# A change to a kernel

A Trainium2 kernel in raw Bass. Each change is traced through the code before it is run; then its result is given, and at the end why.

## The inputs

From the reference program:

~~~python
D_MODEL = 1024
BATCH = 1
SEQ = 512
DEPTH = 2
HEAD_DIM = 64
MOBA_HEADS = 8
MOBA_BLOCK = 256
MOBA_TOPK = 3
MOBA_QCHUNK = 16
DIFF_HEADS = 4
DIFF_HEAD_DIM = 64
DIL_HEADS = 8
DIL_CONFIGS = ((128, 1), (512, 4), (2048, 16))
DIL_BLOCK = 128
MLA_HEADS = 4
MLA_Q_RANK = 256
MLA_KV_RANK = 128
MLA_NOPE_DIM = 128
MLA_ROPE_DIM = 64
MLA_V_DIM = 128
ROPE_THETA = 10000.0
Q_BLOCK = 128
REL_BUCKETS = 32
REL_MAX_DIST = 1024
N_BIAS_HEADS = MOBA_HEADS + DIFF_HEADS + DIL_HEADS
D_FF = 2816
CONV_WIDTH = 3
EPS = 1e-6
NEG = -1e30
N_EVEN = (DEPTH + 1) // 2
N_ODD = DEPTH // 2
MOBA_W = MOBA_HEADS * HEAD_DIM
DIFF_QK_W = DIFF_HEADS * 2 * DIFF_HEAD_DIM
DIFF_V_W = DIFF_HEADS * 2 * DIFF_HEAD_DIM
EVEN_IN_SPLIT = (MOBA_W, MOBA_W, MOBA_W, DIFF_QK_W, DIFF_QK_W, DIFF_V_W)
EVEN_IN = sum(EVEN_IN_SPLIT)
EVEN_MIX = MOBA_W + DIFF_V_W
DIL_W = DIL_HEADS * HEAD_DIM
ODD_IN_SPLIT = (DIL_W, DIL_W, DIL_W, MLA_Q_RANK, MLA_KV_RANK, MLA_ROPE_DIM)
ODD_IN = sum(ODD_IN_SPLIT)
def setup_inputs(seed=0):
    out = dict(first_inputs(seed))
    for name, value in second_inputs(seed + 1).items():
        if name != "x":
            out[name + "_2"] = value
    return out
def setup_inputs(seed=0):
    import zlib
    import numpy as np
    out = dict(_drawn_inputs(seed))
    spreads = {}
    factors = {'diff_lambda': 4.474,
     'diff_subln': 2.765,
     'odd_norm1': 7.144,
     'mla_q_norm': 8.0,
     'mla_kv_norm': 8.0,
     'ffn_conv_b': 3.023,
     'qk_norm_q_2': 7.352,
     'qk_norm_k_2': 6.979,
     'conv_b_2': 4.908}
    for name, (base, spread) in spreads.items():
        noise = np.random.default_rng([zlib.crc32(name.encode()), seed]).standard_normal(out[name].shape)
        drawn = base * np.exp(spread * noise) if base else spread * noise
        out[name] = __import__('jax').numpy.asarray(drawn.astype(out[name].dtype))
    for name, factor in factors.items():
        out[name] = (out[name] * factor).astype(out[name].dtype)
    return out
~~~

## The kernel

This version passes the check below. Parts that the changes do not touch are left out, as marked.

~~~python
from contextlib import ExitStack
import math
import numpy as np
import concourse.bass as bass
from concourse import mybir
F = mybir.dt.float32
FR = mybir.dt.float32r
ALU = mybir.AluOpType
ACT = mybir.ActivationFunctionType
S = 512
P = 128
DT = 8
# ... lines 13 to 16 left out
STRIP = 14 * 64
# ... lines 18 to 33 left out
    at, n = {}, 0
    for name, k in COLS1 + COLS2:
        at[name] = n
# ... lines 37 to 39 left out
CAT, CPER, NCOLS = column_starts()
STRIP_PARTS = {"causal": 4, "diff": 4, "na": 2}
def counts(kind, seg=None, fin=0, mix=0):
    c = dict(e=SEGMENTS[seg][0] if seg else 0, a=0, b=0, u=0, g=0, v=0, n=fin, s=0, h=0, x=0, z=0,
             m=0, d=fin, r=0, st=0, df=0, pl=0)
    if kind == "x_in":
        c.update(s=1 + DT, h=DT)
    elif kind == "v":
        c.update(v=1)
# ... lines 49 to 55 stand in the diff
        c.update(a=8, b=8, u=16, g=4, d=4 * UNIT_LINKS[kind])
    elif kind == "mla_cq":
        c.update(a=1, b=1, d=fin)
    elif kind == "mla_kv":
        c.update(a=1, b=1, d=2)
    elif kind == "norm_small":
        c.update(d=1)
    elif kind == "norm_post":
        c.update(s=1 + DT, h=DT, x=DT, d=fin + DT)
    elif kind == "norm_final":
        c.update(s=1 + DT, h=DT, x=DT)
    elif kind == "out":
        c.update(a=4, b=4, s=1 + DT, h=0 if mix else DT)
    elif kind == "up1":
        c.update(a=FT, b=FT, z=FT, d=fin + FT * 2)
    elif kind == "up2":
        c.update(a=FT, b=FT, z=FT, d=fin + FT * 5)
    elif kind == "merge":
        c.update(a=24, b=24, m=8, d=4 * 2)
    elif kind == "axial_kv":
        c.update(b=3, v=1, d=fin + TURN_LINKS, r=1)
    elif kind == "pool":
        c.update(a=5, pl=4, d=(1 + 2 + 3 + 4) + 4 * 2)
# ... lines 79 to 81 left out
UNIT_LINKS = {"causal": 8, "na": 8 + 2, "diff": 8 + 4 + 1 + 3, "axial": 8, "mla": 4 + 1}
# ... lines 83 to 87 left out
Y_TURN = {"moba": (15, 23, 28, 36), "diff": (15, 23, 30, 38)}
Y_TURN["dil"] = Y_TURN["na"] = Y_TURN["moba"]
TURN = dict(scale=3, square=4, sum=5, root=5, cosine=6, rotate=7, turn=9)
PHASES1 = [
    ("x_in", counts("x_in")),
    ("moba_q0", counts("q0", "moba_q0")), ("moba_v", counts("v", "moba_v", fin=1)), ("moba", counts("causal", "moba_qk")),
    ("diff_q0", counts("q0", "diff_q0")), ("diff_v", counts("v", "diff_v")), ("diff", counts("diff", "diff_qk")),
# ... lines 95 to 104 left out
PHASES2 = [
    ("axial_kv", counts("axial_kv", "axial_kv", fin=1)), ("pool", counts("pool", "pool")),
    ("axial", counts("axial", "axial_q")),
    ("na_q0", counts("q0", "na_q0")), ("na_v", counts("v", "na_v")), ("na", counts("na", "na_qk")),
# ... lines 109 to 115 left out
    at, now = {}, {k: 0 for k in KEYS}
    for name, c in PHASES1 + PHASES2:
        at[name] = dict(now)
# ... lines 119 to 135 left out
def build(nc, x_in, weights, consts, cols_in, lam_in, rel_in, rpb_in, strips_rel, strips_na, out):
    with ExitStack() as ctx:
        def sb(name, shape, dt=F, stack=None):
            return (stack or ctx).enter_context(nc.sbuf_tensor(name, shape, dt))
        def sem(name):
            return ctx.enter_context(nc.semaphore(name))
# ... lines 142 to 166 left out
        probsT = [sb(f"probsT{i}", [P, S], F, inner) for i in range(2)]
        y_tok = [sb(f"y_tok{i}", [P, QT, P], F, inner) for i in range(2)]
        strip = [sb(f"strip{i}", [P, STRIP], F, inner) for i in range(2)]
        inner.close()
        region.close()
        region = ExitStack()
        squares = sb("squares", [P, DT, S], F, region)
        region.close()
        fence = sb("fence", [P, 2 * FT * S])
# ... lines 176 to 182 stand in the diff
        ident = sb("ident", [P, P])
        ones = sb("ones", [P, P])
        onesblk = sb("onesblk", [P, P])
        perm = [sb(f"perm{i}", [P, P]) for i in range(2)]
        rope = sb("rope", [P, 2, S])
        causal = sb("causal", [P, S])
        zero = sb("zero", [P, 1])
        namask = sb("namask", [P, 64])
        edge = sb("edge", [P, 4 * 16])
# ... lines 192 to 195 left out
        mn, den, rden, lrd, ss, rs4 = (stats[:, 8 * i:8 * i + 8] for i in range(6))
        held = stats[:, 58:59], stats[:, 59:60]
        rq_root = stats[:, 100:108]
        rq = stats[:, 108:116]
        rsT = stats[:, 96:100]
        neglam = stats[:, 48:49]
        lam2 = stats[:, 49:51]
        lame = stats[:, 51:53]
        rel_sb = y_tok[0][0:32, 0, 0:20]
# ... lines 205 to 210 stand in the diff
        key_rope = tmp[4]
        PA, PB, S0, S1, T0, T1, O0, O1 = (
            ctx.enter_context(nc.psum_tensor(n, [P, S], F))
            for n in ("PA", "PB", "S0", "S1", "T0", "T1", "O0", "O1"))
        SB, TB, OB = (S0, S1), (T0, T1), (O0, O1)
        GATE, VALUE, GELU, PROD = S0, S1, T0, T1
        const_in, table_in = sem("const_in"), sem("table_in")
        x_arrived = [sem(f"x_arrived{j}") for j in range(DT // 2)]
        skew_out = [sem(f"skew_out{i}") for i in range(3)]
        rope_in, rope_free = sem("rope_in"), sem("rope_free")
        raw_in = [sem("raw_in0"), sem("raw_in1")]
        w_head, w_split, entry_done = sem("w_head"), sem("w_split"), sem("entry_done")
        pa_taken, pb_taken = sem("pa_taken"), sem("pb_taken")
        s_ready, s_taken, p_ready = sem("s_ready"), sem("s_taken"), sem("p_ready")
# ... lines 225 to 231 stand in the diff
        diag_ready, spread_ready = sem("diag_ready"), sem("spread_ready")
        sm_sq, sm_ss, sm_std, sm_f, sm_hi, sm_split = (
            sem(n) for n in ("sm_sq", "sm_ss", "sm_std", "sm_f", "sm_hi", "sm_split"))
        hh_ready, h_ready, x_post = sem("hh_ready"), sem("h_ready"), sem("x_post")
        gate_f = sem("gate_f")
        gelu_ready, act_f, act_hi, act_split = sem("gelu_ready"), sem("act_f"), sem("act_hi"), sem("act_split")
        m_f, m_hi, m_split, gate_ready, gate_done = sem("m_f"), sem("m_hi"), sem("m_split"), sem("gate_ready"), sem("gate_done")
        dvc = sem("dve_chain")
        yn_ss, yn_std, y_normed = sem("yn_ss"), sem("yn_std"), sem("y_normed")
        ax_sq, ax_ss, ax_n, ax_rot, ax_done = (sem(n) for n in ("ax_sq", "ax_ss", "ax_n", "ax_rot", "ax_done"))
        qn_ready, kn_ready, qr_ready, qr_raw, qr_rot, qr_done = (
            sem(n) for n in ("qn_ready", "kn_ready", "qr_ready", "qr_raw", "qr_rot", "qr_done"))
        kr_rot, kr_done = sem("kr_rot"), sem("kr_done")
        pool_f, pool_hi, pool_split, pool_out, pool_yhi = (
            sem(n) for n in ("pool_f", "pool_hi", "pool_split", "pool_out", "pool_yhi"))
        lam_dot, lam_exp, u_ready, u_done = sem("lam_dot"), sem("lam_exp"), sem("u_ready"), sem("u_done")
        stored = sem("stored")
# ... lines 249 to 253 left out
        def _(sp):
            def entry_pair(name, b, base, i):
                width = SEGMENTS[name][1]
                for s in range(2):
                    sp.wait_ge(w_split, b["e"] + 2 * i + s + 1)
                    sp.dma_start(raw[s][:, 0:width], flat(weights[name][bass.ds(base + 2 * i + s, 1)])
                                 ).then_inc(raw_in[s], 16)
            def entries(name, b, layer=None, first=0):
                count = SEGMENTS[name][0]
                base = 0 if layer is None else layer * count
                if first < count // 2:
                    with sp.Fori(first, count // 2) as i:
# ... lines 266 to 286 stand in the diff
                    for s in range(2):
                        strips(name, i, layer, s, b)
                if name == "moba_qk":
                    sp.wait_ge(skew_out[0], 16)
                if name == "diff_qk":
                    sp.wait_ge(skew_out[1], 16)
                group_strips(0)
                entry_pair(name, b, base, 0)
# ... lines 295 to 301 left out
            def skew(dst, src, semaphore):
                sp.dma_start(dst, src.rearrange("h (c n) -> h c n", c=1).to_broadcast(dst.shape)).then_inc(semaphore, 16)
# ... lines 304 to 306 left out
            sp.dma_start(rope[:, :, :], consts["rope_mla"]).then_inc(rope_in, 16)
            entries("diff_v", here("diff_v"))
            groups("diff_qk", here("diff"), "out0")
# ... lines 310 to 317 left out
            sp.wait_ge(rope_free, 1)
            sp.dma_start(rope[:, :, :], consts["rope_axial"]).then_inc(rope_in, 16)
            sp.wait_ge(skew_out[2], 16)
            with sp.Fori(0, LAYERS2) as layer:
# ... lines 322 to 326 left out
                groups("na_qk", here("na", layer), "merge", layer)
# ... lines 328 to 330 left out
            for j in range(DT):
                sp.wait_ge(x_post, START["norm_final"]["x"] + LAYERS2 * PER["x"] + j + 1)
                sp.dma_start(out[j * P:j * P + P, :], x[:, j, :]).then_inc(stored, 16)
            sp.wait_ge(stored, 16 * DT)
        @block.gpsimd
        def _(pool):
            nc.gpsimd.memset(zero[:, :], 0.0).then_inc(w_split, 1)
            nc.gpsimd.memset(one[:, :], 1.0).then_inc(w_split, 1)
            def split(name, b):
                count, width = SEGMENTS[name]
                with pool.Fori(0, count // 2) as i:
                    for s in range(2):
# ... lines 343 to 345 left out
                        nc.gpsimd.tensor_tensor(zero[:, :], zero[:, :], zero[:, :], ALU.add)
# ... lines 347 to 356 left out
        def _(pe):
            mm = nc.tensor.matmul
            def three(dst, wslices, rhs, first, last):
                h_, l_ = wslices
                rh, rl = rhs
                mm(dst, h_, rh, start=first, stop=False)
                mm(dst, h_, rl, start=False, stop=False)
                return mm(dst, l_, rh, start=False, stop=last)
# ... lines 365 to 381 left out
            def stat(b, spread_now=True):
                pe.wait_ge(acc_done, b["s"])
                pe.wait_ge(o_taken, b["u"] + 2)
                for t in range(QT):
                    last = mm(O1[:, 2 * t:2 * t + 2], acc[:, t * P:t * P + P], ones[:, 0:2], start=True, stop=True)
# ... lines 387 to 389 left out
            def spread(b):
                pe.wait_ge(diag_ready, b["n"] + 1)
                mm(O0[:, :], ones[:, :], acc[:, :], start=True, stop=True).then_inc(spread_ready, 1)
            def stat_small(at, srcs):
                for j in range(srcs):
                    pe.wait_ge(sm_sq, at + j + 1)
                    last = mm(O0[:, :], ones[:, :], tmp[j % 2][:, :], start=(j == 0), stop=(j == srcs - 1))
                last.then_inc(sm_ss, 1)
            def v_projection(b, y_in_banks=False, between=()):
                pe.wait_ge(s_taken, b["u"] + 2)
# ... lines 400 to 403 left out
                for e in range(4):
                    pe.wait_ge(w_split, b["e"] + e + 3)
                    s = e % 2
                    for kk in range(2):
                        k = 2 * e + kk
                        pe.wait_ge(h_ready, b["h"] - DT + k + 1)
                        for t in range(QT):
                            c = slice(t * P, t * P + P)
                            W = wh[s][:, kk * S:kk * S + S], wl[s][:, kk * S:kk * S + S]
                            mm(banks[t][:, :], hh[:, k, c], W[0], start=(k == 0), stop=False)
                            mm(banks[t][:, :], hh[:, k, c], W[1], start=False, stop=False)
                            last = mm(banks[t][:, :], hl[:, k, c], W[0], start=False, stop=(k == DT - 1))
# ... lines 416 to 420 left out
            def attend(b, n, kind, vcols, dv, wide_q=False, ahead=None, plan=None):
                u, g = b["u"], b["g"]
                for t in range(n + 3):
                    if t < n:
                        head, qt = t // 4, t % 4
                        L = S if kind == "axial" else (qt + 1) * P
                        pe.wait_ge(s_taken, u + t + 1)
                        if wide_q:
                            mm(SB[t % 2][:, 0:L], q_sb[:, qt * P:qt * P + P], k_sb[:, 0:L], start=True, stop=False)
                            mm(SB[t % 2][:, 0:L], qr_sb[:, qt * P:qt * P + P], key_rope[:, 0:L], start=False,
                               stop=True).then_inc(s_ready, 1)
                        else:
                            r = slice(64 * head, 64 * head + 64)
                            mm(SB[t % 2][:, 0:L], q_sb[r, qt * P:qt * P + P], k_sb[r, 0:L], start=True,
                               stop=True).then_inc(s_ready, 1)
# ... lines 436 to 439 left out
                    tt = t - 2
                    if 0 <= tt < n:
                        L = S if kind == "axial" else (tt % 4 + 1) * P
                        pe.wait_ge(p_ready, u + tt + 3)
                        pe.wait_ge(pt_copied, u + tt + 1)
                        if tt < 2:
                            pe.wait_ge(y_split, 2 * g + 1)
                        transposed(tt, L).then_inc(pt_ready, 1)
                    tv = t - 3
                    if 0 <= tv < n:
                        L = S if kind == "axial" else (tv % 4 + 1) * P
                        pe.wait_ge(pt_copied, u + tv + 3)
                        pe.wait_ge(o_taken, u + tv + 1)
                        weighted(tv, L, dv, lambda k: vcols(tv // 4, k)).then_inc(o_ready, 1)
# ... lines 454 to 456 left out
                for half in range(2):
                    for qt in (2 * half, 2 * half + 1):
                        last = nc.tensor.transpose(TB[half][:, qt % 2 * P:qt % 2 * P + P], y_tok[0][:, qt, :], ident[:, :])
                    last.then_inc(yt_ready, 1)
            def transposed(t, L):
                for k in range(L // P):
                    last = nc.tensor.transpose(TB[t % 2][:, k * P:k * P + P], probs[t % 2][:, k * P:k * P + P], ident[:, :])
                return last
            def weighted(t, L, dv, values):
                for k in range(L // P):
                    last = mm(OB[t % 2][:, 0:dv], probsT[t % 2][:, k * P:k * P + P], values(k), start=(k == 0),
                              stop=(k == L // P - 1))
                return last
            def qk_part(b, lo, hi, h_from=None):
                for j in range(lo, hi):
                    s, k = j // DT, j % DT
                    bank, taken, at = ((PA, pa_taken, b["a"]), (PB, pb_taken, b["b"]))[s]
# ... lines 474 to 487 left out
            def attention(b, b0, kind, last_parts=(), last_plan=()):
                u = b["u"]
                full = kind == "na"
                turns = Y_TURN[kind]
                end = turns[3]
                parts = sum((qk_parts({**b, **{n: b[n] + m * g for n, m in (("e", 2), ("a", 1), ("b", 1))}},
                                      2 * (b["g"] + max(g - 1, 0)) + 1)
                             for g in range(3)), []) + list(last_parts)
                slots = FILL * 3 + list(last_plan)
# ... lines 497 to 518 stand in the diff
                        part()
                    tt = t - 2
                    if 0 <= tt < 32:
                        if tt < 2:
                            pe.wait_ge(v_copied, 4 * b["v"] - 1 + tt)
                        pe.wait_ge(p_ready, u + tt + 3)
                        pe.wait_ge(pt_copied, u + tt + 1)
                        transposed(tt, span(tt)).then_inc(pt_ready, 1)
                    tv = t - 3
                    if 0 <= tv < 32:
                        if tv == 0:
# ... lines 530 to 536 stand in the diff
                            c = g * P + head * 64
                            weighted(tv, span(tv), 64, lambda k: V[:, k, c:c + 64]).then_inc(o_ready, 1)
            def y_turn(b, g, kind):
                if kind == "diff":
                    pe.wait_ge(y_normed, b["df"] + g + 1)
                else:
                    pe.wait_ge(o_taken, b["u"] + 8 * g + 8 + 2)
                if g < 3:
                    pe.wait_ge(pb_taken, b["b"] + min(g + 2, 3) + 1)
                for qt in range(QT):
                    last = nc.tensor.transpose((PB if g < 3 else O0)[:, qt * P:qt * P + P], y_tok[g % 2][:, qt, :],
                                               ident[:, :])
                last.then_inc(yt_ready, 2)
            def q_part(b, lo, hi):
                for k in range(lo, hi):
                    s = k // 4
                    if k == 0:
                        pe.wait_ge(pa_taken, b["a"] + 1)
# ... lines 555 to 559 left out
            def k_sum(bb, r_):
                pe.wait_ge(pb_taken, bb + 1)
                pe.wait_ge(ax_sq, r_ + 1)
                mm(PB[:, :], onesblk[:, :], tmp[3][:, :], start=True, stop=True).then_inc(ax_ss, 1)
            def q_sum(bb, r_):
                pe.wait_ge(pb_taken, bb + 1)
                pe.wait_ge(ax_sq, r_ + 1)
                for t in range(QT):
                    last = mm(PB[:, 2 * t:2 * t + 2], tmp[3][:, t * P:t * P + P],
                              onesblk[:, :].rearrange("p (h d) -> p h d", h=2)[:, :, 0], start=True, stop=True)
                last.then_inc(ax_ss, 1)
            def turn_rotate(bb, r_, src):
                pe.wait_ge(pb_taken, bb + 2)
                pe.wait_ge(ax_n, r_ + 1)
                mm(PB[:, :], perm[1][:, :], src[:, :], start=True, stop=True).then_inc(ax_rot, 1)
# ... lines 575 to 584 left out
            def mla(b):
                with pe.Fori(0, 2) as i:
                    for hd in range(2):
# ... lines 588 to 590 left out
                        pe.wait_ge(pa_taken, bi["a"] + 1)
# ... lines 592 to 595 left out
                        pe.wait_ge(pa_taken, bi["a"] + 2)
# ... lines 597 to 600 left out
                        mm(O0[:, :], perm[0][:, :], tmp[2][:, :], start=True, stop=True).then_inc(qr_rot, 1)
                        pe.wait_ge(pb_taken, bi["b"] + 2)
                        for t in range(QT):
                            c = slice(t * P, t * P + P)
                            W = wsl(hd, 0, P, 640)
                            mm(PB[:, c], yh[:, 10, c], W[0], start=True, stop=False)
                            mm(PB[:, c], yh[:, 10, c], W[1], start=False, stop=False)
                            last = mm(PB[:, c], yl[:, 10, c], W[0], start=False, stop=True)
                        last.then_inc(entry_done, 1)
                        pe.wait_ge(pa_taken, bi["a"] + 3)
# ... lines 611 to 613 left out
            def out_tiles(b, rhs, split_sem, split_at, per_tile, first=0):
                with pe.Fori(first, 4) as i:
                    pe.wait_ge(split_sem, split_at - per_tile)
                    pe.wait_ge(pa_taken, b["a"] + i + 1)
# ... lines 618 to 620 left out
            def out_part(b, s, k):
                bank, taken, at = ((PA, pa_taken, b["a"]), (PB, pb_taken, b["b"]))[s]
# ... lines 623 to 629 left out
            def up(b):
                def gate_and_value(i, h_from=None):
                    pe.wait_ge(pa_taken, b["a"] + i + 1)
# ... lines 633 to 639 left out
            def down(b):
                with pe.Fori(0, 4) as i:
                    for j, (bank, taken, key) in enumerate(((PA, pa_taken, "a"), (PB, pb_taken, "b"))):
# ... lines 643 to 651 left out
            def gate_part(b, k):
                if k == 0:
                    pe.wait_ge(pa_taken, b["a"] + 1)
# ... lines 655 to 665 left out
            def merge(b):
                def tiles(i, first):
                    for q in range(first, 6):
                        n = q % 3
                        pe.wait_ge(pa_taken, b["a"] + 6 * i + q + 1)
# ... lines 671 to 678 left out
            def axial_kv(b):
                pe.wait_ge(pb_taken, b["b"] + 1)
                pe.wait_ge(s_taken, b["u"] + 2)
                pe.wait_ge(pt_copied, b["u"] + 2)
                pe.wait_ge(y_split, 2 * b["g"] + 1)
                for k in range(DT):
# ... lines 685 to 688 left out
                    for t, bank in enumerate((S0, S1, T0, T1)):
                        c = slice(t * P, t * P + P)
                        mm(bank[:, 0:P], hh[:, k, c], W[0], start=(k == 0), stop=False)
                        mm(bank[:, 0:P], hh[:, k, c], W[1], start=False, stop=False)
                        mm(bank[:, 0:P], hl[:, k, c], W[0], start=False, stop=(k == DT - 1))
# ... lines 694 to 697 left out
            def pool_tiles(b, kv, ax):
                def pool_u(g):
                    pe.wait_ge(pa_taken, b["a"] + g + 1)
# ... lines 701 to 704 left out
                pe.wait_ge(pa_taken, b["a"] + 5)
# ... lines 706 to 712 left out
            def low_tiles(b, h_from=None):
                for s, (bank, taken, key) in enumerate(((PA, pa_taken, "a"), (PB, pb_taken, "b"))):
                    pe.wait_ge(taken, b[key] + 1)
                    project(bank[:, :], s, b["e"] + s, h_from=h_from if s == 0 else None).then_inc(entry_done, 1)
            def key_turn(b):
                pe.wait_ge(pb_taken, b["b"] + 2)
                pe.wait_ge(o_taken, b["u"] + 2)
                mm(O1[:, :], perm[0][:, :], c3[3][:, :], start=True, stop=True).then_inc(kr_rot, 1)
            pe.wait_ge(const_in, 16 * NFIRST)
            mm(S0[0:20, :], rel_sb, onehot[:, 0:S], start=True, stop=True).then_inc(u_ready, 1)
            mm(S1[0:20, 0:P], rel_sb, onehot[:, S:640], start=True, stop=True).then_inc(u_ready, 1)
# ... lines 724 to 737 left out
            attention(H("diff"), H("diff_q0"), "diff", first_out, [1, 1, 1, 1, 1, 1, 0, 0, 0, 2, 2, 1, 1, 1, 1])
# ... lines 739 to 757 left out
            with pe.Fori(0, LAYERS2) as l:
# ... lines 759 to 763 left out
                attention(H("na", l), H("na_q0", l), "na", first_gate, [1] * 12)
# ... lines 765 to 770 left out
        def _(act):
# ... lines 772 to 781 left out
            def renew_out(b, gain_at):
                with act.Fori(0, 4) as i:
                    for j, (taken, key) in enumerate(((pa_taken, "a"), (pb_taken, "b"))):
# ... lines 785 to 802 left out
            def soften(u, t, L):
                act.wait_ge(s_taken, u + t + 3)
                act.wait_ge(pt_ready, u + t + 1)
                A(probs[t % 2][:, 0:L], biased[t % 2][:, 0:L], ACT.Exp, scale=-1.0, bias=mn[:, t % 8:t % 8 + 1],
                  accum_out=den[:, t % 8:t % 8 + 1]).then_inc(p_ready, 1)
            def copy_turned(u, t, L):
                act.wait_ge(pt_ready, u + t + 3)
                act.wait_ge(o_ready, u + t + 1)
                A(probsT[t % 2][:, 0:L], TB[t % 2][:, 0:L], ACT.Copy).then_inc(pt_copied, 1)
# ... lines 812 to 815 left out
            def units(b, n, kind, ytile, ahead=None):
                u, g = b["u"], b["g"]
                act.wait_ge(o_taken, u + 2)
                for t in range(n + 2):
                    if t < n:
                        soften(u, t, S if kind == "axial" else (t % 4 + 1) * P)
                    tt = t - 2
                    if 0 <= tt < n:
                        copy_turned(u, tt, S if kind == "axial" else (tt % 4 + 1) * P)
                    if ahead is not None and t == TURN["square"]:
                        q_square(ahead["a"] + 2, b["gain"])
                    if ahead is not None and t == TURN["root"]:
                        q_root(ahead["r"])
                y_heads(g, tile(yh, ytile))
            def attention(b, kind, ytile):
                u, turns = b["u"], Y_TURN[kind]
                scale = SUBG if kind == "diff" else 1.0
# ... lines 833 to 842 stand in the diff
                        A(rs4[:, 4:8], ss[:, 0:4], ACT.Sqrt, scale=1.0 / P, bias=eps[:, 0:1]).then_inc(yn_std, 1)
                    if t - 1 in turns:
                        g = turns.index(t - 1)
                        act.wait_ge(yt_ready, 2 * (b["g"] + g) + 3)
                        A(tile(yh, ytile + g), (PB if g < 3 else O0)[:, :], ACT.Copy, scale=scale).then_inc(y_hi, 2)
            def turn_square(taken, at):
                act.wait_ge(taken, at)
                A(tmp[3][:, :], tmp[2][:, :], ACT.Square).then_inc(ax_sq, 1)
            def q_square(at, gain):
                turn_square(pa_taken, at)
# ... lines 853 to 864 left out
            def mla(b):
                with act.Fori(0, 2) as i:
                    for hd in range(2):
# ... lines 868 to 872 left out
                        act.wait_ge(s_ready, bi["u"] + 1)
                        A(q_sb[:, :], PA[:, :], ACT.Copy, scale=-MLA_SCALE).then_inc(pa_taken, 1)
# ... lines 875 to 881 left out
            def merge(b, l):
                with act.Fori(0, 4) as i:
                    for q in range(6):
                        n = q % 3
                        act.wait_ge(pa_taken, b["a"] + 6 * i + q + 2)
# ... lines 887 to 923 left out
            attention(H("diff"), "diff", 4)
# ... lines 925 to 930 left out
            act.wait_ge(pa_taken, H("mla_kv")["a"] + 2)
# ... lines 932 to 938 left out
            with act.Fori(0, LAYERS2) as l:
# ... lines 940 to 957 left out
                attention(H("na", l), "na", 8)
# ... lines 959 to 965 left out
        def _(dve):
# ... lines 967 to 990 left out
            def add_squares(b, j, buf):
                dve.wait_ge(sq_ready, b["q"] + j + 1)
                dve.wait_ge(acc_done, b["s"] + j + 1)
                TT(acc[:, :], acc[:, :], buf, ALU.add).then_inc(acc_done, 1)
# ... lines 995 to 1012 left out
            def norm_post(b, gcol, gain_at):
                factor(b); spread_factor(b)
                def renew(j):
# ... lines 1016 to 1019 left out
                    TT(x[:, j, :], x[:, j, :], tmp[3 + j % 2][:, :], ALU.add).then_inc(x_post, 1)
# ... lines 1021 to 1032 left out
            def v_copy(b):
                dve.wait_ge(o_ready, b["u"] + 2)
                for t in range(QT):
# ... lines 1036 to 1039 left out
                    TS(V[:, t, :], (S0, S1, T0, T1)[t][:, :], rsT[:, t:t + 1], None, ALU.mult).then_inc(v_copied, 1)
            def score(u, t, kind, L, bias):
                dve.wait_ge(s_ready, u + t + 2)
                dve.wait_ge(p_ready, u + t + 1)
                c = t % 8
                if kind == "axial":
                    at = 2 * (t % 4) + t // 4
                    TS(biased[t % 2][:, 0:L], SB[t % 2][:, 0:L], rq[:, at:at + 1], None, ALU.mult, ALU.min,
                       accum_out=mn[:, c:c + 1]).then_inc(s_taken, 1)
                else:
                    v.memset(held[t % 2], 0.0)
                    v.tensor_tensor_reduce(biased[t % 2][:, 0:L], SB[t % 2][:, 0:L], bias, 1.0, BIG * 4, ALU.add, ALU.min,
                                           mn[:, c:c + 1]).then_inc(s_taken, 1)
# ... lines 1053 to 1055 left out
            def y_low(g, ytile):
                for half in range(2):
                    dve.wait_ge(y_hi, 2 * g + half + 1)
                    c = slice(half * 256, half * 256 + 256)
                    TT(tile(yl, ytile)[:, c], TB[half][:, 0:256], tile(yh, ytile)[:, c].bitcast(F),
                       ALU.subtract).then_inc(y_split, 1)
            def units(b, n, kind, ytile, ahead=None):
                u, g = b["u"], b["g"]
                dv = P if kind == "mla" else 64
                for t in range(n + 4):
                    if t < n:
                        L = S if kind == "axial" else (t % 4 + 1) * P
                        score(u, t, kind, L, causal[:, (3 - t % 4) * P:S])
                    if 0 <= t - 2 < n:
                        invert(u, t - 2)
                    tv = t - 4
                    if 0 <= tv < n:
                        dve.wait_ge(o_ready, u + tv + 3)
                        if tv == 0:
                            dve.wait_ge(yt_ready, 2 * g + 1)
                        c = 0 if dv == P else 64 * (tv // 4)
                        TS(y_tok[0][:, tv % 4, c:c + dv], OB[tv % 2][:, 0:dv], rden[:, tv:tv + 1], None,
                           ALU.mult).then_inc(o_taken, 1)
                    if ahead is not None:
                        if t == TURN["scale"]:
                            scale_q(ahead)
                        elif t == TURN["cosine"]:
                            q_cosine(ahead["r"])
                        elif t == TURN["turn"]:
                            link(v.reciprocal(rq, rq_root))
# ... lines 1086 to 1100 stand in the diff
                        op1=ALU.add).then_inc(o_taken, 1)
            def y_squares(b, g):
# ... lines 1103 to 1109 stand in the diff
                link(v.reciprocal(rs4[:, 0:4], rs4[:, 4:8]))
                for qt in range(QT):
                    y = y_tok[g % 2][:, qt, :]
                    ins = TS(y, y, rs4[:, qt:qt + 1], None, ALU.mult)
                    if qt < 3:
# ... lines 1115 to 1123 stand in the diff
            def take_q(b, g):
                dve.wait_ge(entry_done, b["e"] + 3)
                STT(out=queries[g % 2][:, :], in0=PA[:, :], scalar=-0.125, in1=rs[:, :], op0=ALU.mult,
                    op1=ALU.mult).then_inc(pa_taken, 1)
            def take_k(b, g):
                dve.wait_ge(entry_done, b["e"] + 4)
                TT(keys[g % 2][:, :], PB[:, :], rs[:, :], ALU.mult).then_inc(pb_taken, 1)
            def attention(b, kind, ytile, after=None):
# ... lines 1132 to 1154 stand in the diff
                        y_scale(b, t - 4, kind)
                    if t < 24 and t % 8 == Q_AT:
                        take_q(ahead(g), g + 1)
                    if t < 24 and t % 8 == K_AT:
                        take_k(ahead(g), g + 1)
                    if after is not None and t == 29:
                        take_q(after, 0)
                    if after is not None and t == 36:
                        take_k(after, 0)
                    if kind == "diff" and t >= 12 and t % 8 == 4:
                        y_squares(b, t // 8 - 1)
                    if kind == "diff" and t >= 13 and t % 8 == 5:
                        y_norm(b, t // 8 - 1)
                    if t - 2 in turns:
                        g = turns.index(t - 2)
                        dve.wait_ge(y_hi, 2 * (b["g"] + g) + 2)
                        STT(out=yl[:, ytile + g, :], in0=(PB if g < 3 else O0)[:, :], scalar=SUBG if kind == "diff" else 1.0,
                            in1=yh[:, ytile + g, :].bitcast(F), op0=ALU.mult, op1=ALU.subtract).then_inc(y_split, 2)
                done(4 * UNIT_LINKS.get(kind, UNIT_LINKS["causal"]))
# ... lines 1174 to 1185 left out
            def turn(c, bb, r_, dst):
# ... lines 1187 to 1190 left out
                TT(dst, tmp[0][:, :], tmp[1][:, :], ALU.add).then_inc(ax_done, 1)
            def scale_q(b):
# ... lines 1193 to 1196 left out
                TT(tmp[2][:, :], PA[:, :], rs[:, :], ALU.mult).then_inc(pa_taken, 1)
            def axial_kv(b, l):
# ... lines 1199 to 1201 left out
                for t, bank in enumerate((S0, S1, T0, T1)):
                    TS(tmp[4][:, t * P:t * P + P], bank[:, 0:P], rsT[:, t:t + 1], None, ALU.mult).then_inc(v_copied, 1)
            def axial(b, l):
                b = after_first(b)
                with dve.Fori(0, 3) as i:
                    chain_at(b["d"] + TURN_LINKS + i * (UNIT_LINKS["axial"] + TURN_LINKS))
                    units(step(b, i, **STEP["axial"]), 8, "axial", i, ahead=step(b, i + 1, **STEP["axial"]))
                chain_at(b["d"] + TURN_LINKS + 3 * (UNIT_LINKS["axial"] + TURN_LINKS))
                units(step(b, 3, **STEP["axial"]), 8, "axial", 3)
            def mla(b):
                per = 4 + 1
                with dve.Fori(0, 2) as i:
                    for hd in range(2):
# ... lines 1215 to 1218 left out
                        STT(out=tmp[0][:, :], in0=tmp[2][:, :], scalar=-MLA_SCALE, in1=rope[:, 0, :], op0=ALU.mult,
                            op1=ALU.mult).then_inc(pa_taken, 1)
                        dve.wait_ge(kn_ready, bi["ml"] + 1)
                        dve.wait_ge(s_ready, bi["u"] + 1)
# ... lines 1223 to 1225 left out
                        dve.wait_ge(pa_taken, b["a"] + 4 * i + 2 * hd + 2)
                        TT(qr_sb[:, :], tmp[0][:, :], tmp[1][:, :], ALU.add).then_inc(qr_done, 1)
# ... lines 1228 to 1232 left out
            def x_add(b, e_per, gain_at):
                clear(b)
                with dve.Fori(0, 4) as i:
                    for j, (bank, taken) in enumerate(((PA, pa_taken), (PB, pb_taken))):
                        dve.wait_ge(entry_done, b["e"] + e_per * (2 * i + j + 1) + 2)
                        xt = tile(x, 2 * i + j)
                        TT(xt, xt, bank[:, :], ALU.add).then_inc(taken, 1)
                        remainder(b, 2 * i + j, gain_at)
                        add_squares(b, 2 * i + j, tmp[j][:, :])
            def mix_copy(b, e_per):
                clear(b)
                with dve.Fori(0, 4) as i:
                    for j, (bank, taken) in enumerate(((PA, pa_taken), (PB, pb_taken))):
# ... lines 1246 to 1248 left out
            def conv(dst, src, col, taps, last):
                w = lambda k: cols[:, bass.ds(col + k, 1)]
                link(TS(dst[:, :], src[:, :], w(taps[0][0]), w(3), ALU.mult, ALU.add))
                for n, (k, d) in enumerate(taps[1:]):
                    lo, hi = (d, S) if d > 0 else (0, S + d)
                    ins = STT(out=dst[:, lo:hi], in0=src[:, lo - d:hi - d], scalar=w(k), in1=dst[:, lo:hi], op0=ALU.mult,
                              op1=ALU.add)
# ... lines 1256 to 1259 left out
            def up(b, col, two):
# ... lines 1261 to 1263 left out
                with dve.Fori(0, FT) as i:
# ... lines 1265 to 1268 left out
                    TT(GATE[:, :], PA[:, :], rs[:, :], ALU.mult).then_inc(pa_taken, 1)
                    dve.wait_ge(pa_taken, b["a"] + i + 2)
# ... lines 1271 to 1283 left out
            def merge(b):
                with dve.Fori(0, 4) as i:
                    chain_at(b["d"] + i * 2)
                    for q in range(6):
# ... lines 1288 to 1290 left out
                        TT(tmp[3][:, :], PA[:, :], rs[:, :], ALU.mult).then_inc(pa_taken, 1)
# ... lines 1292 to 1295 left out
                        else:
                            TT(tmp[2][:, :], PB[:, :], tmp[0][:, :], ALU.mult).then_inc(pb_taken, 1)
                            dve.wait_ge(pb_taken, b["b"] + 6 * i + q + 2)
                            ins = TT(tmp[1][:, :], tmp[1][:, :], tmp[2][:, :], ALU.add)
# ... lines 1300 to 1308 left out
            def pooling(b, kv, ax, l):
                def front(g):
                    w = 2 << g
                    dve.wait_ge(entry_done, b["e"] + g + 3)
                    TT(wide[:, 16:16 + S], PA[:, :], rs[:, :], ALU.mult).then_inc(pa_taken, 1)
                    dve.wait_ge(pa_taken, b["a"] + g + 2)
                    src = wide
                    for k in range(g + 1):
                        dst = pooled[k % 2]
                        lo = (2 << k) - 1
                        link(TT(dst[:, lo:536], src[:, lo:536], src[:, lo - (1 << k):536 - (1 << k)], ALU.add))
# ... lines 1320 to 1332 left out
                dve.wait_ge(s_ready, kv["u"] + 1)
# ... lines 1334 to 1348 left out
            creds = ([entry_done] * 2 + [pa_taken, pb_taken, s_ready] + [s_taken] * 2 + [p_ready] * 2 + [pt_ready] * 2
# ... lines 1350 to 1357 left out
            link(STT(out=ubias[0:20, 0:S], in0=S0[0:20, :], scalar=-1.0, in1=negmask[:, 0:S], op0=ALU.mult, op1=ALU.add))
            STT(out=ubias[0:20, S:640], in0=S1[0:20, 0:P], scalar=-1.0, in1=negmask[:, S:640], op0=ALU.mult,
                op1=ALU.add).then_inc(u_done, 1)
            for k in range(2):
                v.tensor_tensor_reduce(tmp[1][:, 64 * k:64 * k + 64], lam[:, 128 * k:128 * k + 64], lam[:, 128 * k + 64:128 * k + 128],
                                       1.0, 0.0, ALU.mult, ALU.add, lam2[:, k:k + 1]).then_inc(lam_dot, 1)
# ... lines 1364 to 1367 left out
            link(TS(neglam, lame[:, 0:1], -LAM_INIT, None, ALU.add))
# ... lines 1369 to 1374 left out
            v_copy(H("diff_v")); attention(H("diff"), "diff", 4)
# ... lines 1376 to 1378 left out
            def take_low(b, j):
                dve.wait_ge(entry_done, b["e"] + j % 2 + 3)
                TT(c3[j][:, :], (PA, PB)[j % 2][:, :], rs[:, :], ALU.mult).then_inc((pa_taken, pb_taken)[j % 2], 1)
# ... lines 1382 to 1396 left out
            TT(key_rope[:, :], probsT[0][:, :], probsT[1][:, :], ALU.add).then_inc(kr_done, 1)
# ... lines 1398 to 1405 left out
            with dve.Fori(0, LAYERS2) as l:
# ... lines 1407 to 1410 left out
                dve.wait_ge(s_ready, q0["u"] + 1)
                take_q(q0, 0); take_k(q0, 0); v_copy(H("na_v", l))
                attention(H("na", l), "na", 8)
# ... lines 1414 to 1424 left out
PHASE_OF = {"moba_qk": "moba", "diff_qk": "diff", "dil_qk": "dil", "mla_head": "mla", "axial_q": "axial", "na_qk": "na"}
# ... lines 1426 to 1543 left out
def kernel(**inputs):
# ... lines 1545 to 1551 left out
    arrays.update({f"w_{k}": v for k, v in streams.items()})
    constants = shape_constants()
    arrays.update({f"c_{k}": v for k, v in constants.items()})
# ... lines 1555 to 1564 left out
~~~

## The check

Each version is built for the chip and then run in the instruction-level simulator with its race detector on. The run must end, and the outputs must be finite and agree with the reference within bounds. A version can fail by a data race, a semaphore race, a deadlock, NaN or inf, wrong values, a read of memory that it has not written, or a refusal by the build. The simulator fills memory that was never written with NaN and refuses most reads of bytes that still belong to an earlier tile.

## Change 1, to the kernel above

~~~diff
--- before.py
+++ after.py
@@ -49,7 +49,7 @@
     elif kind == "q0":
         c.update(a=1, b=1)
     elif kind in ("causal", "na", "diff"):
-        c.update(a=3, b=3, u=32, g=4, st=4 * STRIP_PARTS[kind], d=4 * UNIT_LINKS[kind], df=4 if kind == "diff" else 0)
+        c.update(a=3, b=3, u=32, g=4, st=2 * STRIP_PARTS[kind], d=4 * UNIT_LINKS[kind], df=4 if kind == "diff" else 0)
     elif kind == "axial":
         c.update(a=3, b=8, u=32, g=4, d=4 * (UNIT_LINKS[kind] + TURN_LINKS), r=4)
     elif kind == "mla":
@@ -176,7 +176,8 @@
         raw = [sb(f"raw{i}", [P, 1536]) for i in range(2)]
         wh = [sb(f"wh{i}", [P, 1536], FR) for i in range(2)]
         wl = [sb(f"wl{i}", [P, 1536], FR) for i in range(2)]
-        tmp = [sb(f"tmp{i}", [P, S]) for i in range(5)]
+        tmps = sb("tmps", [P, 5, S])
+        tmp = [tmps[:, i, :] for i in range(5)]
         rs = sb("rs", [P, S])
         acc = sb("acc", [P, S])
         cols = sb("cols", [P, NCOLS])
@@ -205,6 +206,7 @@
         onehot = strip[0][0:32, 0:640]
         negmask = strip[1][0:20, 0:640]
         ubias = wide = sb("wide", [P, 640])
+        strips_at = strip, [tmps[:, 2 * i:2 * i + 2, :].rearrange("p a n -> p (a n)") for i in range(2)]
         pooled = strip[0][:, 0:640], strip[1][:, 0:640]
         c3 = [biased[0], biased[1], probs[0], probs[1]]
         queries, keys = (q_sb, qr_sb), (k_sb, kr_sb)
@@ -225,7 +227,7 @@
         pt_ready, pt_copied = sem("pt_ready"), sem("pt_copied")
         o_ready, o_taken = sem("o_ready"), sem("o_taken")
         yt_ready, y_hi, y_split = sem("yt_ready"), sem("y_hi"), sem("y_split")
-        strip_in = [sem("strip_in0"), sem("strip_in1")]
+        strip_in = [[sem(f"strip_in{i}{s}") for s in range(2)] for i in range(2)]
         v_ready, v_copied = sem("v_ready"), sem("v_copied")
         sq_ready, acc_done, st_ready = sem("sq_ready"), sem("acc_done"), sem("st_ready")
         std_ready, rs_ready = sem("std_ready"), sem("rs_ready")
@@ -266,21 +268,22 @@
                         entry_pair(name, b, base, i)
             quarter = [bass.AP(strips_rel.tensor, P - 1 - 32 * z, [[32 * 640, 20], [639, 32], [1, S]]) for z in range(4)]
             def strips(name, i, layer, s, b):
-                sp.wait_ge(s_taken, b["u"] + 2 if i == 0 else b["u"] + 8 * i + 4 * s - 2)
+                sp.wait_ge(s_taken, b["u"] + 2 + (0, 1, 8, 16)[i])
+                at = strips_at[i % 2][s]
                 if name == "na_qk":
                     head = layer * 8 + 2 * i + s
                     for rr in range(2):
                         src = bass.AP(strips_na.tensor, (1 - rr) * 127 + 63,
                                       [[64 * 1905, 16], [1904, 64], [127, 14], [1, 64]])
-                        sp.dma_start(strip[s][64 * rr:64 * rr + 64, :].rearrange("p (j k) -> p j k", j=14),
+                        sp.dma_start(at[64 * rr:64 * rr + 64, 0:STRIP].rearrange("p (j k) -> p j k", j=14),
                                      src[bass.ds(head, 1)].rearrange("a p j k -> (a p) j k")
-                                     ).then_inc(strip_in[s], 16)
+                                     ).then_inc(strip_in[i % 2][s], 16)
                 else:
                     head = {"moba_qk": 2 * i + s, "diff_qk": 8 + i, "dil_qk": 12 + 2 * i + s}[name]
                     for z in range(4):
-                        sp.dma_start(strip[s][32 * z:32 * z + 32, 0:S],
+                        sp.dma_start(at[32 * z:32 * z + 32, 0:S],
                                      quarter[z][bass.ds(head, 1)].rearrange("a p n -> (a p) n")
-                                     ).then_inc(strip_in[s], 16)
+                                     ).then_inc(strip_in[i % 2][s], 16)
             def groups(name, b, follow, layer=None):
                 base = 0 if layer is None else layer * SEGMENTS[name][0]
                 def group_strips(i):
@@ -497,22 +500,24 @@
                 slots += [0] * (end + 1 - len(slots))
                 assert sum(slots) == len(parts)
                 def span(t):
-                    return S if full else (t % 4 + 1) * P
+                    return S if full else (t // 2 % 4 + 1) * P
+                def score(t):
+                    g, head, qt = t // 8, t % 2, t // 2 % 4
+                    if t == 0:
+                        pe.wait_ge(pa_taken, b0["a"] + 2)
+                        pe.wait_ge(pb_taken, b0["b"] + 2)
+                    elif t % 8 == 0:
+                        pe.wait_ge(pa_taken, b["a"] + g + 1)
+                        pe.wait_ge(pb_taken, b["b"] + g + 1)
+                    if t < 2:
+                        pe.wait_ge(v_copied, 4 * b["v"] - 3 + t)
+                    pe.wait_ge(s_taken, u + t + 1)
+                    r = slice(64 * head, 64 * head + 64)
+                    mm(SB[head][:, 0:span(t)], queries[g % 2][r, qt * P:qt * P + P], keys[g % 2][r, 0:span(t)],
+                       start=True, stop=True).then_inc(s_ready, 1)
                 for t in range(end + 1):
-                    if t < 32:
-                        g, head, qt = t // 8, t // 4 % 2, t % 4
-                        if t == 0:
-                            pe.wait_ge(pa_taken, b0["a"] + 2)
-                            pe.wait_ge(pb_taken, b0["b"] + 2)
-                        elif t % 8 == 0:
-                            pe.wait_ge(pa_taken, b["a"] + g + 1)
-                            pe.wait_ge(pb_taken, b["b"] + g + 1)
-                        if t < 2:
-                            pe.wait_ge(v_copied, 4 * b["v"] - 3 + t)
-                        pe.wait_ge(s_taken, u + t + 1)
-                        r = slice(64 * head, 64 * head + 64)
-                        mm(SB[t % 2][:, 0:span(t)], queries[g % 2][r, qt * P:qt * P + P], keys[g % 2][r, 0:span(t)],
-                           start=True, stop=True).then_inc(s_ready, 1)
+                    if t < 32 and t % 2 == 0:
+                        score(t); score(t + 1)
                     if t in turns:
                         y_turn(b, turns.index(t), kind)
                     for part in parts[sum(slots[:t]):sum(slots[:t + 1])]:
@@ -530,7 +535,7 @@
                             pe.wait_ge(y_split, 2 * b["g"] + 1)
                         pe.wait_ge(pt_copied, u + tv + 3)
                         pe.wait_ge(o_taken, u + tv + 1)
-                        g, head = tv // 8, tv // 4 % 2
+                        g, head = tv // 8, tv % 2
                         if kind == "diff":
                             weighted(tv, span(tv), P, lambda k: V[:, k, g * P:g * P + P]).then_inc(o_ready, 1)
                         else:
@@ -833,10 +838,10 @@
                 act.wait_ge(o_taken, u + 2)
                 for t in range(turns[3] + 2):
                     if t < 32:
-                        soften(u, t, S if kind == "na" else (t % 4 + 1) * P)
+                        soften(u, t, S if kind == "na" else (t // 2 % 4 + 1) * P)
                     tt = t - 2
                     if 0 <= tt < 32:
-                        copy_turned(u, tt, S if kind == "na" else (tt % 4 + 1) * P)
+                        copy_turned(u, tt, S if kind == "na" else (tt // 2 % 4 + 1) * P)
                     if kind == "diff" and t >= 12 and t % 8 == 4:
                         g = (t - 12) // 8
                         act.wait_ge(yn_ss, 4 * b["df"] + 4 * g + 4)
@@ -1086,15 +1091,15 @@
                             turn(-0.125, ahead["b"], ahead["r"], q_sb[:, :])
                 y_low(g, ytile)
             def y_scale(b, t, kind):
-                u, g, qt, c = b["u"], t // 8, t % 4, t % 8
-                if kind == "diff" and c >= 4:
+                u, g, qt, c, head = b["u"], t // 8, t // 2 % 4, t % 8, t % 2
+                if kind == "diff" and head:
                     link(TT(lrd[:, c:c + 1], rden[:, c:c + 1], neglam, ALU.mult))
                 dve.wait_ge(o_ready, u + t + 3)
                 y = y_tok[g % 2][:, qt, :]
                 if kind != "diff":
-                    at = 64 * (c // 4)
+                    at = 64 * head
                     TS(y[:, at:at + 64], OB[t % 2][:, 0:64], rden[:, c:c + 1], None, ALU.mult).then_inc(o_taken, 1)
-                elif c < 4:
+                elif not head:
                     TS(y, OB[t % 2][:, 0:P], rden[:, c:c + 1], None, ALU.mult).then_inc(o_taken, 1)
                 else:
                     STT(out=y, in0=OB[t % 2][:, 0:P], scalar=lrd[:, c:c + 1], in1=y, op0=ALU.mult,
@@ -1103,7 +1108,7 @@
                 dve.wait_ge(o_taken, b["u"] + 8 * g + 8 + 2)
                 for qt in range(QT):
                     y = y_tok[g % 2][:, qt, :]
-                    v.tensor_tensor_reduce(tmp[0][:, qt * P:qt * P + P], y, y, 1.0, 0.0, ALU.mult, ALU.add,
+                    v.tensor_tensor_reduce(tmp[1][:, qt * P:qt * P + P], y, y, 1.0, 0.0, ALU.mult, ALU.add,
                                            ss[:, qt:qt + 1]).then_inc(yn_ss, 1)
             def y_norm(b, g):
                 dve.wait_ge(yn_std, b["df"] + g + 1)
@@ -1115,9 +1120,9 @@
                         link(ins)
                     else:
                         ins.then_inc(y_normed, 1)
-            def mask_strip(head, at):
-                dve.wait_ge(strip_in[head], at)
-                st = strip[head][:, :].rearrange("p (j k) -> p j k", j=14)
+            def mask_strip(g, head, at):
+                dve.wait_ge(strip_in[g % 2][head], at)
+                st = strips_at[g % 2][head][:, 0:STRIP].rearrange("p (j k) -> p j k", j=14)
                 link(STT(out=st, in0=st, scalar=-1.0,
                          in1=namask[:, :].rearrange("p (j k) -> p j k", j=1).to_broadcast([P, 14, 64]),
                          op0=ALU.mult, op1=ALU.add))
@@ -1132,23 +1137,21 @@
                 u, turns = b["u"], Y_TURN[kind]
                 full = kind == "na"
                 per_group = 16 * STRIP_PARTS.get(kind, STRIP_PARTS["causal"])
-                arrived = lambda g: 16 * b["st"] + per_group * (g + 1)
+                arrived = lambda g: 16 * b["st"] + per_group * (g // 2 + 1)
                 ahead = lambda g: {**b, "e": b["e"] + 2 * g}
                 chain_at(b["d"])
                 if full:
-                    mask_strip(0, arrived(0))
+                    mask_strip(0, 0, arrived(0)); mask_strip(0, 1, arrived(0))
                 for t in range(turns[3] + 3):
-                    g, head, qt = t // 8, t // 4 % 2, t % 4
-                    if full and t < 32 and t % 8 == 2:
-                        mask_strip(1, arrived(g))
-                    if full and t < 24 and t % 8 == 6:
-                        mask_strip(0, arrived(g + 1))
+                    g, head, qt = t // 8, t % 2, t // 2 % 4
+                    if full and t < 24 and t % 8 in (4, 5):
+                        mask_strip(g + 1, head, arrived(g + 1))
                     if t < 32:
                         if not full and qt == 0:
-                            dve.wait_ge(strip_in[head], arrived(g))
+                            dve.wait_ge(strip_in[g % 2][head], arrived(g))
                         L = S if full else (qt + 1) * P
                         at = (6 - 2 * qt) * 64 if full else (3 - qt) * P
-                        score(u, t, kind, L, strip[head][:, at:at + L])
+                        score(u, t, kind, L, strips_at[g % 2][head][:, at:at + L])
                     if 0 <= t - 2 < 32:
                         invert(u, t - 2)
                     if 0 <= t - 4 < 32:
~~~

### Trace

1. Hunks in order.
- `counts`: `st` becomes `2 * STRIP_PARTS[kind]`.
- `tmp` becomes five slices of one tensor `tmps`.
- `strips_at`: even groups use `strip`, odd groups use tmps 0-1 (head 0) and 2-3 (head 1).
- `strip_in`: a 2x2 grid of semaphores.
- `strips`: new `s_taken` thresholds, destinations and semaphores.
- PE: `score(t); score(t + 1)` at even t; head = t%2, qt = t//2%4; `span` and `weighted` follow.
- Act: lengths use t//2.
- DVE: `y_scale` by parity; `y_squares` scratch moves to tmp[1]; `mask_strip` takes g; masks at t%8 in (4,5); `arrived` uses g//2.

2. Allocation. Five [P,512] fp32 tensors become one [P,5,512], 10240 bytes per partition either way. Two semaphores are added, and the printed list stays below the 256 on the core, of which some are reserved. `tmps[:, 0:2, :]` flattens to 1024 contiguous elements, above STRIP = 896. `tmp[i][:, :]` slices normally.

3. Strip counts. Causal and diff issue 4 DMAs per strip, so each semaphore gains 64 per group and serves two groups: 128 = 16*8 = 16*st. `arrived(0)` and `arrived(1)` give base+64 on different semaphores; `arrived(2)` and `arrived(3)` give base+128. For na, 2 DMAs give 32 per group and 64 per phase = 16*4. The next phase's base matches.

4. Can a strip DMA overwrite a strip still being read? The score increment of unit t brings `s_taken` to u+t+3. Group 2 waits u+10, so scores 0..7 (group 0) are done. Group 3 waits u+18, so scores 0..15 are done, covering group 1. Group 0 waits u+2, all earlier scores. The two fills of one semaphore are ordered too: DVE passed `arrived(0)` before score 0, and the second fill follows score 7. This closes overwrite and semaphore ambiguity.

5. Does group 1 overwrite live tmp data? It waits u+3, the completion of score 0. Earlier DVE uses of tmp precede that in DVE order. In axial, tmp[2] feeds the Act square, then PE `q_sum` reads tmp[3]; both precede PE's score 0, on which DVE's score waits. In setup, the `lam` products in tmp[1] also precede. tmp[4], which is `key_rope`, lies outside both views. During attention, printed `take_q`, `take_k` and `y_scale` use no tmp. `y_squares` does, in diff only, and diff strips occupy 0:512 of each view, i.e. tmp[0] and tmp[2]. The new scratch tmp[1] is the unused half of head 0's view. na fills 896 columns, reaching tmp[1] and tmp[3], but has no `y_squares`. Closed.

6. Setup aliases: `onehot` and `negmask` sit in `strip`; the moba group 0 DMA waits `skew_out[0]`, as before. `pooled` belongs to the pool phase, ahead of axial's scores, so na's u+2 wait covers it.

7. Does paired scoring deadlock? At PE t=0, score(1) needs s_taken >= u+2, the credits. At t=8, score(9) needs u+10, so DVE scores 0..7. DVE score 7 needs p_ready u+8, i.e. soften 5, which needs transpose 3, issued at PE t=5. DVE iteration 6 also needs weighted(2), issued at PE t=5. At t=30, score(31) needs score 29; reaching it DVE passes y_scale(24), whose weighted(24) was issued at PE t=27. No cycle.

8. Turns. Diff turn 2 at PE t=30 needs y_norm(2) at DVE t=29, whose score(29) was issued at PE t=28. Its `yn_std` comes from Act t=28, after soften 28 and copy 26; copy 26 needs weighted(24) (PE t=27) and transpose 26 (PE t=28). Moba turn 2 at t=28 needs y_scale(23) at DVE t=27, whose weighted(23) was issued at PE t=26. Both close.

9. Banks. SB[head] equals SB[t%2], which DVE reads. Score(1) into S1 waits v_copied 4v-2, the second V copy. The paired matmuls use rows 0-63 and 64-127; the Trainium skill (PSUM) forbids different row tiles in one bank at once, but S0 and S1 are different banks. `s_taken` orders reuse of each bank.

10. Lengths at t=5: qt=2, so PE span 384, DVE L=384, Act (5//2%4+1)*128 = 384. At t=31: qt=3, 512. Bias offset (3-qt)*P matches. The values column g*P+head*64 and destination 64*head use t%2 consistently.

11. Diff combine: unit 2k writes y, unit 2k+1 reads it as `in1=y`, now one unit apart instead of four. weighted(t) waits o_taken u+t+1, covering only scales up to t-2, so the old transitive order no longer covers t-1. Is the same-engine read after write unordered? The Trainium skill (VectorE) says DRAIN does not make this safe, but a semaphore or one intervening DVE op does. Between the two lie score(t+4), the reciprocal of `invert`, and `link(TT(lrd...))`. The body of `link` is left out; lrd is consumed straight afterwards, so `link` serves as the increment plus wait. DVE is a strict FIFO and waiting for the later op's completion covers the earlier write. This is the narrowest ordering here, and it closes on `link(TT(lrd[:, c:c + 1], ...))`.

12. y_tok reuse: unit 16 is scaled after weighted(16) at PE t=19, behind y_turn(0) at PE t=15. Unit 24 follows PE t=27, behind y_turn(1) at t=23.

13. Masks: two before the loop, then t=4,5,12,13,20,21, in all 8 links = 4*2, as in UNIT_LINKS. The diff lrd links stay 4 per group. Mask for group 2 at t=12 needs a DMA gated on score 7; group 3 at t=20 needs score 15. Each precedes its use at t=16 or 24.

14. SP: every new threshold is lower than the old (3 against 6, 10 against 14, 18 against 22), so SP waits shorten. Where `group_strips` stands among later `entry_pair` calls is left out, as is whether i is a Python integer, which `(0, 1, 8, 16)[i]` needs. The split of pair 1 needs only pair 0's matmuls in PE's group 0 slots, no later DVE mask, so no printed line makes a cycle.

15. Weighing: counts, buffer lifetimes, banks and index mapping close. The riskiest new access is the odd-group strip DMA into tmp, closed by the u+3 wait and by `y_squares` moving to tmp[1]; the next is the adjacent y read-after-write, closed by the lrd link. Residual risk lies in left-out uses of tmp and the hidden SP loop. The forecast is a pass.

Verdict before the run: it passes the check (chance of passing: 82 in 100).

### Result

The version passed the check. It also gave the right result on a Trainium2 chip.

## Why change 1 passed

A near version failed with a semaphore race:

~~~text
SemaphoreRace: DVE (I-10362) waits for semaphore $128 strip_in0 >= 128, which can be met by SP (I-110) (incremented it to 80), SP (I-111) (incremented it to 96), SP (I-112) (incremented it to 112), SP (I-113) (incremented it to 128) and also by SP (I-113) (incremented it to 128), SP (I-124) (incremented it to 144), SP (I-125) (incremented it to 160), SP (I-126) (incremented it to 176): on hardware the wait may pass after either.
~~~

From that version to this one (the hunks that bear on the fault; 2 others are left out):

~~~diff
--- before.py
+++ after.py
@@ -50,5 +50,5 @@
         c.update(a=1, b=1)
     elif kind in ("causal", "na", "diff"):
-        c.update(a=3, b=3, u=32, g=4, st=4 * STRIP_PARTS[kind], d=4 * UNIT_LINKS[kind], df=4 if kind == "diff" else 0)
+        c.update(a=3, b=3, u=32, g=4, st=2 * STRIP_PARTS[kind], d=4 * UNIT_LINKS[kind], df=4 if kind == "diff" else 0)
     elif kind == "axial":
         c.update(a=3, b=8, u=32, g=4, d=4 * (UNIT_LINKS[kind] + TURN_LINKS), r=4)
@@ -228,5 +228,5 @@
         o_ready, o_taken = sem("o_ready"), sem("o_taken")
         yt_ready, y_hi, y_split = sem("yt_ready"), sem("y_hi"), sem("y_split")
-        strip_in = [sem("strip_in0"), sem("strip_in1")]
+        strip_in = [[sem(f"strip_in{i}{s}") for s in range(2)] for i in range(2)]
         v_ready, v_copied = sem("v_ready"), sem("v_copied")
         sq_ready, acc_done, st_ready = sem("sq_ready"), sem("acc_done"), sem("st_ready")
@@ -284,5 +284,5 @@
                         sp.dma_start(at[32 * z:32 * z + 32, 0:S],
                                      quarter[z][bass.ds(head, 1)].rearrange("a p n -> (a p) n")
-                                     ).then_inc(strip_in[s], 16)
+                                     ).then_inc(strip_in[i % 2][s], 16)
             def groups(name, b, follow, layer=None):
                 base = 0 if layer is None else layer * SEGMENTS[name][0]
@@ -1138,5 +1138,5 @@
                 full = kind == "na"
                 per_group = 16 * STRIP_PARTS.get(kind, STRIP_PARTS["causal"])
-                arrived = lambda g: 16 * b["st"] + per_group * (g + 1)
+                arrived = lambda g: 16 * b["st"] + per_group * (g // 2 + 1)
                 ahead = lambda g: {**b, "e": b["e"] + 2 * g}
                 chain_at(b["d"])
@@ -1149,5 +1149,5 @@
                     if t < 32:
                         if not full and qt == 0:
-                            dve.wait_ge(strip_in[head], arrived(g))
+                            dve.wait_ge(strip_in[g % 2][head], arrived(g))
                         L = S if full else (qt + 1) * P
                         at = (6 - 2 * qt) * 64 if full else (3 - qt) * P
~~~

The code could most easily have broken in counting strip arrivals. With two buffer sets, group 2's DMAs wait only for `s_taken` at u+10, so they can start after score 7. In a causal or diff phase DVE waits for group 1's strips at t=8 and t=9, just before scores 8 and 9.

In the near version both groups raised one semaphore per head. The message shows `strip_in0 >= 128` reachable through SP (I-110) to (I-113), 80 to 128, or with SP (I-124) to (I-126), 144 to 176, also in flight. The ids likely are groups 1 and 2 of moba, since 64 per group puts group 1's end at 128. The Trainium skill's DMA page states the rule: a DMA's increments come from engines that finish independently, so two in flight on one semaphore can fill the count before the earlier has landed.

Here `strip_in[i % 2][s]` separates adjacent groups. Groups 0 and 2 share a semaphore, but group 2 is issued after score 7, behind DVE's waits at t=0 and t=1 (in na, before the loop). Group 3 needs u+18, behind the waits for group 1. `g // 2 + 1` and `st=2 * STRIP_PARTS[kind]` keep the totals right: 64, then 128 per causal or diff phase, and 32, then 64 per na phase. The chip result applies to this version; the near one has no chip run shown.

The trace in hindsight. The forecast was right. Step 4, with the counts of step 3, decided it: fills of one semaphore are separated by a passed DVE wait.

Step 4 is false in "DVE passed `arrived(0)` before score 0": for head 1 of a causal or diff phase that wait is at t=1, after score 0 and before score 1; score 7 still follows it. Step 11 is false for the last pairs in "Between the two lie score(t+4), the reciprocal of `invert`": unit 29 is scaled at t=33 and unit 31 at t=35, where no score is left, and at t=35 no `invert` either; only the lrd link stands before every odd unit. Step 14 is false in "every new threshold is lower than the old": group 0 is u+2 in both.

Steps 11 and 14 rested on left-out lines, the body of `link` and the SP loop. The pass settles for the check that neither breaks this version, and the chip run gave the right values.

To carry over. When a buffer refilled by DMA is doubled so that the next fill may start earlier, check that each increment which a wait on the semaphore does not count is ordered after that wait or after the increments it counts, and recount its per-phase totals after splitting it.
